# A change to a kernel

A Trainium2 kernel in raw Bass. Each change is traced through the code before it is run; then its result is given, and at the end why.

## The inputs

From the reference program:

~~~python
D_MODEL = 1024
BATCH = 1
SEQ = 256
DEPTH = 2
N_MIXERS = 2
EPS = 1e-6
LRU_WIDTH = 1280
LRU_BLOCKS = 10
LRU_BLOCK_W = LRU_WIDTH // LRU_BLOCKS
LRU_CONV = 4
LRU_C = 8.0
N_HEADS = 16
HEAD_DIM = 64
N_KV = 4
GROUP = N_HEADS // N_KV
N_BRANCH = 3
CMP_BLOCK = 32
CMP_STRIDE = 16
CMP_HIDDEN = 256
SEL_BLOCK = 64
N_SELECT = 8
WINDOW = 512
Q_BLOCK = 64
FORCED_BONUS = 1e4
NEG = -1e30
Q_COLS = N_HEADS * HEAD_DIM
KV_COLS = 2 * N_KV * HEAD_DIM
NSA_IN = Q_COLS + N_BRANCH * KV_COLS + N_BRANCH * N_HEADS
D_FF = 3072
FFN_CONV = 3
GRID_W = 64
CTX_LEN = 256
CONV_W = 512
CONV_K = 31
NA_HEADS = 8
NA_W = NA_HEADS * HEAD_DIM
NA_KH_MAX = 8
NA_KW = 16
NA_QCW = 16
NA_KCW = 32
NA_NCB = GRID_W // NA_QCW
GQA_Q_HEADS = 8
GQA_KV_HEADS = 2
GQA_Q_W = GQA_Q_HEADS * HEAD_DIM
GQA_KV_W = GQA_KV_HEADS * HEAD_DIM
Q_BLOCK_2 = 128
FFN_HIDDEN = ((8 * D_MODEL + 767) // 768) * 256
ROPE_THETA = 10000.0
NEG_2 = -1e30
IN_WIDTH = sum(IN_SPLITS)
_drawn_inputs = setup_inputs
def setup_inputs(seed=0):
    out = dict(first_inputs(seed))
    for name, value in second_inputs(seed + 1).items():
        if name != "x":
            out[name + "_2"] = value
    return out
def setup_inputs(seed=0):
    import zlib
    import numpy as np
    out = dict(_drawn_inputs(seed))
    spreads = {}
    factors = {'lru_gate_b': 3.116,
     'nsa_cmp_b1': 8.0,
     'ffn_conv_b': 3.666,
     'b_mod_2': 4.288,
     'norm1_g_2': 6.2,
     'norm2_g_2': 2.696,
     'conv_b_2': 8.0,
     'conv_ln_g_2': 6.082,
     'conv_ln_b_2': 8.0,
     'na_rpb_2': 8.0,
     'q_norm_g_2': 8.0,
     'k_norm_g_2': 8.0}
    for name, (base, spread) in spreads.items():
        noise = np.random.default_rng([zlib.crc32(name.encode()), seed]).standard_normal(out[name].shape)
        drawn = base * np.exp(spread * noise) if base else spread * noise
        out[name] = __import__('jax').numpy.asarray(drawn.astype(out[name].dtype))
    for name, factor in factors.items():
        out[name] = (out[name] * factor).astype(out[name].dtype)
    return out
~~~

## The kernel

This version passes the check below. Parts that the changes do not touch are left out, as marked.

~~~python
import numpy as np
import concourse.bass as bass
from concourse import mybir
from contextlib import ExitStack
F32 = mybir.dt.float32
F32R = mybir.dt.float32r
ALU = mybir.AluOpType
ACT = mybir.ActivationFunctionType
AX = mybir.AxisListType.X
P = 128
D = 1024
KD = D // P
S = 256
S2 = 2 * S
# ... lines 15 to 21 left out
HEADS = 16
DH = 64
# ... lines 24 to 29 left out
CW = 512
KC = CW // P
# ... lines 32 to 37 left out
TILES = 32
HALF = TILES // 2
SLOTS = 4
JOB = 8
SPLITS = 4
AHEAD = SPLITS - 1
BODIES = 2
# ... lines 45 to 52 left out
    return where
PARAM = columns([
    ("lru_g", KD), ("nsa_g", KD), ("ffn_g", 2 * KD), ("final_g", KD), ("norm1", 2 * KD), ("norm2", 2 * KD),
    ("final2", KD), ("lru_cw", KL * CONV_L), ("lru_cb", KL), ("gate_b", 2 * KL), ("a_param", KL),
    ("ffn_cw", 2 * KF1 * CONV_F), ("ffn_cb", 2 * KF1), ("cmp_b1", 4), ("cmp_pos", 2 * HALF),
    ("b_mod", 2 * 48), ("conv_w", 2 * KC * CONV_K), ("conv_b", 2 * KC), ("ln_g", 2 * KC), ("ln_b", 2 * KC),
# ... lines 59 to 65 stand in the diff
MOD_V = 3
STREAM = [("lru_in", 160, SPLIT), ("lru_gate", 20, DIRECT), ("mod0", TILES * (12 - MOD_V), DIRECT), ("lru_out", 80, DIRECT),
          ("ffn_in0", 384, SPLIT), ("ffn_out0", 192, SPLIT), ("nsa_q", 64, SPLIT), ("nsa_kv", 64, SPLIT),
          ("nsa_v", 32, SPLIT), ("nsa_gate", 8, SPLIT), ("mod0v", 32, VECTOR), ("cmp", 32, DIRECT), ("mod0v", 32, VECTOR), ("cmp", 32, DIRECT),
# ... lines 70 to 76 stand in the diff
        else:
            STREAM += [(f"gates{_l}{_b}", 64, SPLIT)]
        STREAM += [(f"branch{_l}{_b}", 32, DIRECT)]
    STREAM += [(f"out{_l}", 64, SPLIT), (f"mlp_in{_l}a", TILES * HALF_A, SPLIT), (f"mlp_out{_l}a", 16 * HALF_A, SPLIT),
               (f"mlp_in{_l}b", TILES * HALF_B, SPLIT), (f"mlp_out{_l}b", 16 * HALF_B, SPLIT)]
STAGE_HALVES, FIRST_JOB = {}, {}
# ... lines 83 to 100 left out
FIRST_HALF = {n: v[0] for n, v in STAGE_HALVES.items()}
LAST_JOB = {v: j for j, (v, _) in enumerate(JOBS)}
PLACE = {v: HALF_KIND[:v].count(HALF_KIND[v]) for v in range(HALVES)}
DOTS = 8
BANKS = [("lru_in", (5, 5, 5, 5)), ("lru_gate", (3, 3, 2, 2)), ("mod0", (0, 0, 0, 12 - MOD_V)), ("lru_out", (2,) * 4),
         ("ffn_in0", (12,) * 4), ("ffn_out0", (2,) * 4), ("nsa_q", (2,) * 4), ("nsa_kv", (2,) * 4),
# ... lines 107 to 114 stand in the diff
              (f"mlp_in{_l}b", (HALF_B,) * 4), (f"mlp_out{_l}b", (2,) * 4)]
USED, _c = {}, [0, 0, 0, 0]
for _name, _uses in BANKS:
    USED[_name] = list(_c)
    _c = [a + b for a, b in zip(_c, _uses)]
HIDDEN, _c = {}, 0
# ... lines 121 to 123 left out
class Count:
    def __init__(self, base=0):
        self.base, self.k, self.per, self.n = base, 0, 0, None
    def next(self, k=1):
        if self.n is None:
            self.base += k
            return self.base
        self.k += k
        return self.n * self.per + (self.base + self.k)
    def enter(self, per):
        self.per = per
# ... lines 135 to 141 left out
    for c, per in counts:
# ... lines 143 to 161 left out
def attention_jobs(layer=None):
    if layer is None:
        return [("nsa", t, p, q) for t in range(HEADS // 2) for q in range(2) for p in range(2)]
    tiles = (0, 2) if layer == 0 else (0,)
    return [(kind, t, p, q0 + q) for kind in ("gqa", "na") for t in range(4) for q0 in tiles for q in range(2) for p in range(2)]
# ... lines 167 to 182 left out
def used_pair(v, kind, q):
    n = len(key_blocks(kind, q)) * P
    return v.rearrange("p h (b k) -> p (h b) k", b=2)[:, :, 0:n] if kind == "nsa" else v[:, :, 0:n]
def program(nc, wstream, params_in, consts_in, rpb_in, c_in, x_in, out):
    ctx = ExitStack()
    with ctx:
        def sb(name, shape, kind=F32):
            return ctx.enter_context(nc.sbuf_tensor(name, shape, kind))
        def sem(name):
            return ctx.enter_context(nc.semaphore(name))
# ... lines 193 to 201 left out
        eps = sb("eps", [P, 1])
        rs = sb("rs", [P, S2])
        small = sb("small", [P, 320])
# ... lines 205 to 212 left out
        def part(at, *shape):
            n = int(np.prod(shape))
            assert at + n <= ARENA, at + n
            a = arena[:, at:at + n]
            if len(shape) == 2:
                a = a.rearrange("p (a b) -> p a b", b=shape[1])
            if len(shape) == 3:
                a = a.rearrange("p (a b c) -> p a b c", b=shape[1], c=shape[2])
            return a
        def par(name, i=0, n=1):
            return prm[:, PARAM[name] + i:PARAM[name] + i + n]
        def con(name, i, n):
            return cst[:, CONST[name] + i:CONST[name] + i + n]
        ident, rope = (con(n, 0, P) for n in ("ident", "rope"))
# ... lines 227 to 249 left out
        a_rpb = part(2304, 8 * 6, GRID)
        a_y = part(0, KD, S2)
        a_cy = part(5376, KC, S2)
        a_nak, a_nav, a_naq = (part(7424 + 2048 * i, 4, S2) for i in range(3))
        a_sig = part(7424, KD, S2)
        a_c = (part(4096, D), part(15616, D))
# ... lines 256 to 261 stand in the diff
        sq = part(17152, 4, S2)
        scaled = part(17152, 8, S)
        s_cm = small[:, 0:16]
        s_cs = small[:, 16:32]
        s_cr = small[:, 32:48]
        s_max = small[:, 48:56]
# ... lines 268 to 278 stand in the diff
        raw_used = sem("raw_used")
        weights_rounded, weights_ready, weights_used = (sem(n) for n in ("weights_rounded", "weights_ready", "weights_used"))
        pool_written = sem("pool_written")
        params_landed, x_landed, rpb_landed, ctx_landed = sem("params_landed"), sem("x_landed"), sem("rpb_landed"), sem("ctx_landed")
        acc_full = [sem(f"acc_full{b}") for b in range(4)]
        acc_free = [sem(f"acc_free{b}") for b in range(4)]
        squares_ready, sums_ready, root_ready = (sem(n) for n in ("squares_ready", "sums_ready", "root_ready"))
        h_rounded = sem("h_rounded")
        scaled_ready, h_ready = sem("scaled_ready"), sem("h_ready")
        act_tile_ready = sem("act_tile_ready")
        dve_tile_ready = sem("dve_tile_ready")
        silu_ready, mod_turned, mod_taken = sem("silu_ready"), sem("mod_turned"), sem("mod_taken")
        pe_aux_full, pe_aux_free = sem("pe_aux_full"), sem("pe_aux_free")
        operand_ready = sem("operand_ready")
        act_operand_ready = sem("act_operand_ready")
        score_full, score_max, prob_exp, prob_ready = (sem(n) for n in ("score_full", "score_max", "prob_exp", "prob_ready"))
        turned_full, turned_ready, o_full, o_free = (sem(n) for n in ("turned_full", "turned_ready", "o_full", "o_free"))
        dve_step, act_step, pool_step = sem("dve_step"), sem("act_step"), sem("pool_step")
# ... lines 297 to 302 stand in the diff
        rotated, centred = sem("rotated"), sem("centred")
        out_ready, out_stored = sem("out_ready"), sem("out_stored")
        block = ctx.enter_context(nc.Block())
        def split_jobs(one):
            def ahead(stage, g, turn=0):
                job = FIRST_JOB[stage] + g
                per = BODIES * TILES // JOB
                if isinstance(turn, int):
                    job, turn = job + per * turn, 0
                    if job + AHEAD > RUN_LAST[job]:
                        return
                one(job + AHEAD, turn)
# ... lines 315 to 322 left out
        def _(sp):
            sp.dma_start(x[:, :, 0:S], x_in[:, :, 0:S]).then_inc(x_landed, 16)
            def load(v, slot, tiles):
                src = wstream[v:v + 1, :, 0:tiles * P] if isinstance(v, int) else wstream[bass.ds(v, 1), :, 0:tiles * P]
                sp.dma_start(ring[:, slot, 0:tiles * P], src.rearrange("u p n -> (u p) n")).then_inc(landed[slot], 16)
            def free(v, turn):
                o = v - SLOTS
                if HALF_KIND[o] == SPLIT:
                    sp.wait_ge(weights_ready, turn * (SLOTS * HALF // JOB) + (LAST_JOB[o] + 1))
                elif HALF_KIND[o] == DIRECT:
                    sp.wait_ge(raw_used, turn * SLOTS + (PLACE[o] + 1))
                else:
                    sp.wait_ge(mod_summed, turn * SLOTS * DOTS + (PLACE[o] + 1) * DOTS)
# ... lines 336 to 396 left out
        def _(pe):
            state = {"release": None, "closing": None}
            squares, hr, taken = Count(), Count(), Count()
            oper, aoper = Count(), Count()
            jobs_done = Count()
            def mm(*a, **k):
                ins = nc.tensor.matmul(*a, **k)
                if state["release"]:
                    ins.then_inc(state["release"], 1)
                state["release"], state["closing"] = state["closing"], None
                return ins
            def raw(stage, turn=0):
                def tile(t, n=1):
                    half = STAGE_HALVES[stage][t // HALF]
                    if t % HALF == 0:
                        pe.wait_ge(landed[half % SLOTS], turn * 16 + 16 * (half // SLOTS + 1))
# ... lines 413 to 417 left out
            def job(stage, g, n=0):
                j = FIRST_JOB[stage] + g
                pe.wait_ge(weights_ready, n * 4 + (j + 1))
                def tile(t, count=1):
                    return [v[:, j % SPLITS, t * P:(t + count) * P] for v in (w_hi, w_lo)]
                return tile
# ... lines 424 to 432 left out
            def free(stage, b, n):
                pe.wait_ge(acc_free[b], n + USED[stage][b])
            def norm(N):
                for k in range(KD):
                    pe.wait_ge(squares_ready, squares.next())
                    ins = nc.tensor.matmul(psO[:, 0:N], ones[:], sq[:, k % 4, 0:N], start=k == 0, stop=k == KD - 1)
                    if k:
                        ins.then_inc(sums_ready, 1)
# ... lines 441 to 449 stand in the diff
                            pe.wait_ge(h_ready, hr.next(first))
                        ins = product(acc[m][:, 0:N], w(k), h_(k, 0, N), k == 0, k == KD - 1)
                    ins.then_inc(acc_full[m], 1)
# ... lines 453 to 464 stand in the diff
                            free(banks, first_bank + q, 0)
                        left, right = h_(k, q * P, (q + 1) * P), w(k % per * max(width // P, 1), max(width // P, 1))
                        ins = product(acc[first_bank + q][:, 0:width], left, [r[:, 0:width] for r in right], k == 0, k == KD - 1)
                        if k == KD - 1:
                            ins.then_inc(acc_full[first_bank + q], 1)
                job_done()
# ... lines 471 to 490 left out
            def modulation(l):
# ... lines 492 to 495 left out
                for n, j, i in steps(pe, 12 - MOD_V, (taken, 1)):
# ... lines 497 to 501 left out
                    pe.wait_ge(acc_free[3], n + (USED[stage][3] + 1))
                    pe.wait_ge(mod_taken, taken.next())
# ... lines 504 to 506 left out
            def softmax(layer=None):
                jobs = attention_jobs(layer)
                pairs = len(jobs) // 2
                base = jobs_done.base
                for v in range(pairs + 3):
                    if v < pairs:
# ... lines 513 to 516 left out
                        for p in range(2):
                            rows_ = slice(DH * p, DH * p + DH)
                            bank = score_pairs[v % 2][:, p, :]
# ... lines 520 to 529 left out
                    if v >= 4 and v % 2 == 0:
# ... lines 531 to 554 left out
                        for n in range(last + 1):
                            for p in range(2):
                                val, pr, first = terms[p][n]
# ... lines 558 to 601 left out
            for kv in range(2):
                pe.wait_ge(operand_ready, oper.next())
# ... lines 604 to 608 left out
            for m in range(2):
                pe.wait_ge(acc_free[m], USED["cmp"][m] + 1)
# ... lines 611 to 615 left out
            pe.wait_ge(operand_ready, oper.next())
# ... lines 617 to 621 left out
            pe.wait_ge(acc_free[0], USED["cmp2"][0] + 1)
            pe.wait_ge(acc_free[1], USED["cmp2"][1] + 1)
# ... lines 624 to 631 left out
            pe.wait_ge(operand_ready, oper.next(2))
# ... lines 633 to 637 left out
            softmax()
            pe.wait_ge(o_free, jobs_done.base // 4)
            hidden_out("nsa_out", KD, n_q, S, lambda k: None)
            ffn(1)
            def dual(l):
                N = S2 if l == 0 else S
# ... lines 644 to 660 stand in the diff
                        q = 2 * m + e
                        for k in range(KD):
# ... lines 663 to 691 stand in the diff
                    def between(m):
                        if (n, m) == (0, 3):
                            pe.wait_ge(conv_done, KC * (l + 1))
                            for c in range(KC):
                                ins = mm(psT[:, 0:N], ones[:], a_cy[:, c, 0:N], start=c == 0, stop=c == KC - 1)
                            ins.then_inc(pe_aux_full, 1)
                        if (n, m) == (1, 1):
                            for c in range(KC):
                                pe.wait_ge(act_operand_ready, aoper.next())
# ... lines 701 to 703 left out
                for br in range(3):
                    src = (a_naq, a_gq, a_cy)[br]
# ... lines 706 to 708 left out
                    if br == 2:
                        pe.wait_ge(act_operand_ready, aoper.next(KC))
# ... lines 711 to 715 left out
                hidden_out(f"out{l}", KD, [h_hi, h_lo], N, lambda k: pe.wait_ge(h_ready, hr.next()))
                norm(N)
                for p, units in (("a", HALF_A), ("b", HALF_B)):
                    for n, j, i in steps(pe, units, peel=int(p == "a")):
                        first = p == "a" and isinstance(n, int) and n == 0
# ... lines 721 to 727 left out
        def _(act):
            tiles, scaled_c, jobs_done, sums = Count(), Count(), Count(), Count()
            cen = Count()
            def full(stage, b, n):
                act.wait_ge(acc_full[b], n + (USED[stage][b] + 1))
            def freed(stage, b, n):
                act.wait_ge(acc_free[b], n + (USED[stage][b] + 1))
            def go(o, i, f, **k):
                return nc.scalar.activation(o, i, f, **k)
            def root_of(N, bank, width, summed, rows=P):
                act.wait_ge(*summed)
                go(rs[0:rows, 0:N], bank[0:rows, 0:N], ACT.Sqrt, scale=1.0 / width, bias=eps[0:rows, :]).then_inc(root_ready, 1)
# ... lines 740 to 768 left out
            def after(stage):
                return lambda k: freed(stage, k % 4, k // 4)
            def copy(stage, b, n, o, i, func=ACT.Copy, **k):
                full(stage, b, n)
                go(o, i, func, **k).then_inc(acc_free[b], 1)
# ... lines 774 to 796 left out
            for n in range(KL):
                go(l_b[:, n, :], l_r[:, n, :], ACT.Exp, scale=sca[:, 20 + n:21 + n])
                go(l_t[:, n, :], l_r[:, n, :], ACT.Tanh, scale=sca[:, 30 + n:31 + n]).then_inc(act_tile_ready, 1)
                if n % 3 == 2:
                    mod_row(0, n // 3)
            for n in range(KL):
                act.wait_ge(dve_tile_ready, tiles.next())
                go(l_t[:, n, :], l_t[:, n, :], ACT.Sqrt, scale=2.0).then_inc(act_tile_ready, 1)
                if n < 9 - MOD_V:
                    mod_row(0, 3 + n)
            def ffn(l, before):
# ... lines 808 to 810 left out
                for n, j, i in steps(act, 12):
                    ahead(st, 4 * j, i)
                    for e in range(2):
                        ahead(st, 4 * j + 1 + e, i)
                        freed(st, e, n)
                        act.wait_ge(acc_free[2 + e], n + USED[st][2 + e])
                        go(f_gelu[:, e, :], f_conv[:, e, :], ACT.Gelu_apprx_tanh).then_inc(act_tile_ready, 1)
# ... lines 818 to 820 left out
            def softmax(layer=None):
                jobs = attention_jobs(layer)
                pairs = len(jobs) // 2
                base = jobs_done.base
                for v in range(pairs + 4):
                    if 2 <= v < pairs + 2:
# ... lines 827 to 832 left out
                        go(used_pair(pT[:, (2 * u) % 4:(2 * u) % 4 + 2, :], kind, q), used_pair(turn_pair, kind, q), ACT.Copy).then_inc(turned_ready, 1)
                    if v < pairs:
                        kind, t, _, q = jobs[2 * v]
                        act.wait_ge(score_max, base // 2 + v + 1)
                        for p in range(2):
                            j = 2 * v + p
# ... lines 839 to 845 stand in the diff
                        kind, t, _, q = jobs[n]
                        out_ = (base + n) // 4
                        act.wait_ge(o_full, out_ + 1)
                        o = {"nsa": n_q, "na": a_naq, "gqa": a_gq}[kind]
                        go(o[:, t, q * P:(q + 2) * P], out_banks[out_ % 2][:, 0:S], ACT.Copy).then_inc(o_free, 1)
# ... lines 851 to 853 left out
            for s in range(2):
                go(n_c[s], n_c[s], ACT.Silu).then_inc(c_ready, 1)
# ... lines 856 to 875 left out
            for q in range(2):
                act.wait_ge(dve_tile_ready, tiles.next())
                go(s_p[:, q, 0:HEADS * NCMP], s_p[:, q, 0:HEADS * NCMP], ACT.Exp).then_inc(act_tile_ready, 1)
# ... lines 879 to 883 left out
            def dual(l):
                N = S2 if l == 0 else S
                if l == 0:
                    act.wait_ge(ctx_landed, 16)
                    dual_norm(S2, lambda k: act.wait_ge(first_done, k + 1), l, 0)
                else:
                    dual_norm(S2, after("mlp_out0b"), l, 0)
                for n in range(2):
                    for m in range(4):
                        ahead(f"in{l}", 4 * n + m)
                        if m >= 2:
                            e = m - 2
                            act.wait_ge(acc_free[e], USED[f"conv_in{l}"][e] + n)
# ... lines 897 to 927 stand in the diff
                        for m in range(4):
                            ahead(f"gates{l}{br}", 4 * n + m)
                            copy(f"gates{l}{br}", m, n, a_sig[:, 4 * n + m, 0:N], acc[m][:, 0:N], func=ACT.Sigmoid)
                            if (l, br, n, m) == (0, 0, 0, 0):
                                act.wait_ge(c_landed, 64)
                                for s in range(2):
                                    go(a_c[s], a_c[s], ACT.Silu).then_inc(c_ready, 1)
                            if (br, n, m) == (0, 1, 0):
                                for c in range(KC):
                                    act.wait_ge(centred, cen.next())
                                    go(s_p[:, c, 0:N], a_cy[:, c, 0:N], ACT.Square).then_inc(act_operand_ready, 1)
                            if (br, n, m) == (0, 1, 1):
                                root_of(N, psO, CW, (ln_summed, l + 1))
                    if br == 0:
                        for c in range(KC):
                            act.wait_ge(centred, cen.next())
                            go(a_cy[:, c, 0:N], a_cy[:, c, 0:N], ACT.Silu, scale=par("ln_g", l * KC + c),
                               bias=par("ln_b", l * KC + c)).then_inc(act_operand_ready, 1)
                    start_run(f"gates{l}{br + 1}" if br < 2 else f"out{l}")
                for m in range(KD):
                    freed(f"branch{l}2", m % 4, m // 4)
                    go(h_hi[:, m, 0:N], a_y[:, m, 0:N], ACT.Copy).then_inc(h_rounded, 1)
# ... lines 950 to 952 left out
                for p, units in (("a", HALF_A), ("b", HALF_B)):
                    st = f"mlp_in{l}{p}"
                    for n, j, i in steps(act, units):
                        for e in range(2):
                            ahead(st, 4 * j + e, i)
                            act.wait_ge(acc_free[2 + e], n + USED[st][2 + e])
# ... lines 959 to 967 left out
        def _(dve):
            V = nc.vector
            step, roots, at, sums, aux, turn_c, jobs_done, rounded, hn = (Count() for _ in range(9))
            def link(ins):
                ins.then_inc(dve_step, 1)
                dve.wait_ge(dve_step, step.next())
            def full(stage, b, n):
                dve.wait_ge(acc_full[b], n + (USED[stage][b] + 1))
# ... lines 976 to 983 left out
            def h_norm(N, gain, bias=None):
                inverse(N)
                tiles = [(k, s) for k in range(KD) for s in range(N // S)]
# ... lines 987 to 1051 left out
            link(V.tensor_scalar(par("q_g", 0, 2), par("q_g", 0, 2), DH ** -0.5, None, ALU.mult))
# ... lines 1053 to 1105 left out
            def ffn(l):
# ... lines 1107 to 1110 left out
                for n, j, i in steps(dve, 12, (step, 2 * CONV_F - 2), (at, 2)):
                    for e in range(2):
# ... lines 1113 to 1117 left out
                        for d in range(1, CONV_F):
# ... lines 1119 to 1122 left out
                            else:
                                ins.then_inc(acc_free[e], 1)
                    for e in range(2):
                        ahead(st, 4 * j + 2 + e, i)
                        full(st, 2 + e, n)
                        dve.wait_ge(act_tile_ready, at.next())
                        product(f"ffn{l}", n, e, f_prod[:, e, :], f_gelu[:, e, :], acc[2 + e][:, 0:S])
                residual(f"ffn_out{l}", KF1)
            def softmax(layer=None):
                jobs = attention_jobs(layer)
                pairs = len(jobs) // 2
                base = jobs_done.base
                for v in range(pairs + 1):
                    if v < pairs:
# ... lines 1137 to 1147 left out
                            link(ins)
                        if kind == "na" and q < 2:
                            for p in range(2):
                                head = 2 * t + p
                                bias = a_rpb[:, head * 6 + 2 - 2 * q:head * 6 + 6 - 2 * q, :].rearrange("p a b -> p (a b)")
                                sc = score_pairs[v % 2][:, p, 0:S]
# ... lines 1154 to 1161 stand in the diff
                        dve.wait_ge(prob_exp, base + 2 * v)
                        r_ = s_rec[:, i:i + 4] if kind == "nsa" else s_rec[:, i:i + 4:2]
                        link(V.reciprocal(r_, s_sum[:, i:i + 4] if kind == "nsa" else s_sum[:, i:i + 4:2]))
                        if kind == "nsa":
                            g = n_gate[:, q, HEADS:3 * HEADS].rearrange("p (b h) -> p h b", b=2)[:, head_of(kind, t, 0):head_of(kind, t, 1) + 1:GROUP, :]
                            r2 = r_.rearrange("p (h b) -> p h b", b=2)
# ... lines 1168 to 1183 left out
            for m in range(4):
# ... lines 1185 to 1190 left out
                ins.then_inc(acc_free[m], 1)
            for kv in range(2):
                dve.wait_ge(acc_free[2 * kv + 1], USED["nsa_kv"][2 * kv + 1] + 1)
# ... lines 1194 to 1199 left out
                ins.then_inc(operand_ready, 1)
# ... lines 1201 to 1249 left out
            def dual_residual(stage, l, gate, N, chunks):
                for m in range(KD):
# ... lines 1252 to 1257 left out
                    ins.then_inc(acc_free[m % 4], 1)
            def dual_norm(N, which, l):
                h_norm(N, lambda k, s: gn[:, which, s, k:k + 1], lambda k, s: mods[:, l, 24 * which + k, s:s + 1])
            def dual(l):
# ... lines 1262 to 1270 left out
                for n in range(2):
                    ahead(f"in{l}", 4 * n)
                    ahead(f"in{l}", 4 * n + 1)
                    for e in range(2):
                        ahead(f"in{l}", 4 * n + 2 + e)
                        full(f"conv_in{l}", e, n)
                        dve.wait_ge(acc_free[2 + e], USED[f"conv_in{l}"][2 + e] + n + 1)
                        V.tensor_tensor(a_u3[:, 2 * n + e, 0:ns, HALO:HALO + S], acc[e][:, 0:N].rearrange("p (s t) -> p s t", t=S),
                                        s_p[:, e, 0:N].rearrange("p (s t) -> p s t", t=S), ALU.mult).then_inc(acc_free[e], 1)
                for e in range(2):
                    dve.wait_ge(acc_free[e], USED[f"conv_in{l}"][e] + 2)
                cy = a_cy.rearrange("p c (s t) -> p c s t", t=S)
                def conv(c, j):
                    w = prm[:, bass.ds(j + (PARAM["conv_w"] + (l * KC + c) * CONV_K), 1)]
                    return V.scalar_tensor_tensor(out=cy[:, c, 0:ns, :], in0=a_u3[:, c, 0:ns, bass.ds(j, S)], scalar=w, in1=cy[:, c, 0:ns, :],
                                                  op0=ALU.mult, op1=ALU.add)
                for c in range(KC):
                    V.tensor_scalar(cy[:, c, 0:ns, :], a_u3[:, c, 0:ns, 0:S], par("conv_w", (l * KC + c) * CONV_K), par("conv_b", l * KC + c),
                                    ALU.mult, ALU.add).then_inc(dve_step, 1)
                def tap(j):
                    for c in range(KC):
# ... lines 1292 to 1300 stand in the diff
                step.base += (CONV_K - 1) * KC
# ... lines 1302 to 1327 stand in the diff
                    for g in range(8):
                        ahead(f"gates{l}{br}", g)
                        if (br, g) == (0, 4):
                            dve.wait_ge(pe_aux_full, aux.next())
                            link(V.tensor_scalar(rs[:, 0:N], psT[:, 0:N], 1.0 / CW, None, ALU.mult))
                            for c in range(KC):
                                V.tensor_tensor(a_cy[:, c, 0:N], a_cy[:, c, 0:N], rs[:, 0:N], ALU.subtract).then_inc(centred, 1)
                        if (br, g) == (0, 5):
                            inverse(N)
                            for c in range(KC):
                                V.tensor_tensor(a_cy[:, c, 0:N], a_cy[:, c, 0:N], rs[:, 0:N], ALU.mult).then_inc(centred, 1)
# ... lines 1339 to 1342 left out
                    for m in range(KD + 2 * (br == 2)):
# ... lines 1344 to 1347 left out
                        if br == 2 and m >= 2:
                            dve.wait_ge(h_rounded, rounded.next())
# ... lines 1350 to 1353 left out
                        if m < 4:
                            dve.wait_ge(acc_free[m], USED[f"gates{l}{br}"][m] + 2)
                        o, g, a = a_y[:, m, 0:N], a_sig[:, m, 0:N], acc[m % 4][:, 0:N]
                        if br == 0:
                            V.tensor_tensor(o, a, g, ALU.mult).then_inc(acc_free[m % 4], 1)
                        else:
                            link(V.tensor_tensor(s_p[:, m % 2, 0:N], a, g, ALU.mult))
                            V.tensor_tensor(o, o, s_p[:, m % 2, 0:N], ALU.add).then_inc(acc_free[m % 4], 1)
# ... lines 1362 to 1366 left out
                for p, units in (("a", HALF_A), ("b", HALF_B)):
                    st = f"mlp_in{l}{p}"
                    for n, j, i in steps(dve, units):
                        ahead(st, 4 * j, i)
                        ahead(st, 4 * j + 1, i)
                        for e in range(2):
                            ahead(st, 4 * j + 2 + e, i)
                            full(st, 2 + e, n)
                            dve.wait_ge(acc_free[e], n + (USED[st][e] + 1))
# ... lines 1376 to 1379 left out
            norm(S, lambda k: par("final2", k), f_out, out_ready)
def constants():
    c = np.zeros((P, CONST["end"]), np.float32)
    def put(name, a):
        a = a.reshape(P, -1)
# ... lines 1385 to 1391 stand in the diff
            r[i + 16, i] = -1.0
        else:
            r[i - 16, i] = 1.0
    put("rope", r)
    half = DH // 2
    freqs = np.power(np.float32(10000.0), -np.arange(0, half, 2, dtype=np.float32) / half).astype(np.float32)
# ... lines 1398 to 1418 left out
def tiles_of(w):
    k, m = w.shape
    return w.reshape(k // P, P, m // P, P).transpose(2, 0, 1, 3).reshape(-1, P, P)
def rows_of(w):
    k, m = w.shape
    return w.reshape(k // P, P, m // P, P).transpose(0, 2, 1, 3).reshape(-1, P, P)
def pairs(w, half, width=2 * P):
    return [tiles_of(np.concatenate([w[:, i:i + width], w[:, half + i:half + i + width]], axis=1)) for i in range(0, half, width)]
def weight_stream(a):
    out = np.zeros((HALVES, P, HALF, P), np.float32)
    tiles = {name: sum(s[1] for s in STREAM if s[0] == name) for name in STAGE_HALVES}
    def put(name, *parts):
        t = 0
        for part in parts:
            for tile in part:
                out[STAGE_HALVES[name][t // HALF], :, t % HALF, :] = tile
                t += 1
        assert tiles[name] == t, (name, t)
# ... lines 1437 to 1439 left out
    first = 12 - MOD_V
# ... lines 1441 to 1447 left out
    order = [head_of("nsa", t, p) for t in range(HEADS // 2) for p in range(2)]
# ... lines 1449 to 1452 left out
    g = np.zeros((D, P), np.float32)
    g[:, 0:48] = w[:, D + 1536:]
    put("nsa_gate", rows_of(g))
    put("cmp", *[tiles_of(a["nsa_cmp_w1"][0, i]) for i in range(2)])
    put("nsa_out", tiles_of(a["nsa_w_out"][0].reshape(HEADS, DH, D)[order].reshape(D, D)))
    order = [head_of("gqa", t, p) for t in range(4) for p in range(2)]
# ... lines 1459 to 1467 stand in the diff
            put(f"branch{l}{b}", tiles_of(rows))
        put(f"out{l}", tiles_of(a["w_out_2"][l]))
        w = pairs(a["w_ffn_in_2"][l], FF2)
        put(f"mlp_in{l}a", *w[:HALF_A])
        put(f"mlp_in{l}b", *w[HALF_A:])
        put(f"mlp_out{l}a", tiles_of(a["w_ffn_out_2"][l][:HALF_A * 2 * P]))
# ... lines 1474 to 1477 left out
    def put(name, v):
        v = v.reshape(P, -1)
        out[:, PARAM[name]:PARAM[name] + v.shape[1]] = v
# ... lines 1481 to 1495 left out
        put(name, np.concatenate([a[key].T, a[key].T], axis=0))
# ... lines 1497 to 1501 left out
def position_biases(rpb):
    r, qc = np.arange(P) // GRID, np.arange(P) % GRID
    rows = 4 + np.arange(6)[None, :] + (1 - r)[:, None]
# ... lines 1505 to 1525 left out
~~~

## The check

Each version is built for the chip and then run in the instruction-level simulator with its race detector on. The run must end, and the outputs must be finite and agree with the reference within bounds. A version can fail by a data race, a semaphore race, a deadlock, NaN or inf, wrong values, a read of memory that it has not written, or a refusal by the build. The simulator fills memory that was never written with NaN and refuses most reads of bytes that still belong to an earlier tile. The race detector takes semaphore waits and drains, with what follows from them, as order. Queue order serves between TensorE's matmuls and transposes, except in the row-tile case below; on another engine it does not order a compute instruction's write after an earlier compute instruction's read, whatever the distance. It also counts as data races, when nothing orders them, two engines on one PSUM bank and 32-partition quadrant, reads included; two matmuls from different row tiles of one tiling mode into one bank and quadrant; and two Pool instructions in which different Q7 cores both read or both write the same 16 partitions, the cores being counted from each operand's start partition. A wait on an engine's compute instruction covers its earlier compute instructions. Most reads of SBUF or PSUM bytes last written under another tensor's name are refused, padding included.

## Change 1, to the kernel above

~~~diff
--- before.py
+++ after.py
@@ -59,7 +59,7 @@
     ("q_g", 2), ("k_g", 2), ("c", 2 * KD), ("w2k", 2 * P), ("w2v", 2 * DH),
 ])
 CONST = columns([
-    ("ident", P), ("head_sel", 18), ("rope", P), ("cos", S), ("sin", S), ("causal", 2 * S),
+    ("ident", P), ("head_sel", 2), ("rope", P), ("cos", S), ("sin", S), ("causal", 2 * S),
     ("cmp_bias", 2 * HEADS * NCMP), ("cmp_mask", 2 * NCMP), ("na_mask", GRID),
 ])
 SPLIT, DIRECT, VECTOR = "split", "direct", "vector"
@@ -70,7 +70,7 @@
           ("mod0v", TILES * MOD_V - 64, VECTOR), ("nsa_out", 64, DIRECT),
           ("ffn_in1", 384, SPLIT), ("ffn_out1", 192, SPLIT)]
 for _l in range(DEPTH):
-    STREAM += [(f"in{_l}", 192, SPLIT), (f"in_gkv{_l}", 16, SPLIT)]
+    STREAM += [(f"in{_l}", 208, SPLIT)]
     for _b in range(3):
         if _l == 0:
             STREAM += [(f"gates{_l}{_b}", 32, SPLIT), ("mod1", 32, VECTOR), (f"gates{_l}{_b}", 32, SPLIT), ("mod1", 96, VECTOR)]
@@ -107,8 +107,8 @@
          ("nsa_v", (1, 1, 0, 0)), ("nsa_gate", (0, 0, 1, 1)), ("cmp", (1,) * 4),
          ("cmp2", (1, 1, 0, 0)), ("nsa_out", (2,) * 4), ("ffn_in1", (12,) * 4), ("ffn_out1", (2,) * 4)]
 for _l in range(DEPTH):
-    BANKS += [(f"conv_in{_l}", (2,) * 4), (f"naq{_l}", (1,) * 4), (f"nak{_l}", (1,) * 4), (f"nav{_l}", (1,) * 4),
-              (f"gq{_l}", (1,) * 4), (f"gkv{_l}", (1, 0, 1, 1))]
+    BANKS += [(f"conv_in{_l}", (2,) * 4), (f"gq{_l}", (1,) * 4), (f"gkv{_l}", (1, 0, 1, 1)),
+              (f"naq{_l}", (1,) * 4), (f"nak{_l}", (1,) * 4), (f"nav{_l}", (1,) * 4)]
     for _b in range(3):
         BANKS += [(f"gates{_l}{_b}", (2,) * 4), (f"branch{_l}{_b}", (2,) * 4)]
     BANKS += [(f"out{_l}", (2,) * 4), (f"mlp_in{_l}a", (HALF_A,) * 4), (f"mlp_out{_l}a", (2,) * 4),
@@ -256,6 +256,7 @@
         a_gq = part(13568, 4, S2)
         a_gk = part(15616, S2)
         a_gv = part(16640, 4, P)
+        k_sq = part(16128, S2)
         s_p = part(17152, 4, S2)
         n_pT = part(14112, 4, S2)
         a_pT = part(0, 4, S2)
@@ -268,11 +269,12 @@
         s_sum = small[:, 56:64]
         s_rec = small[:, 64:72]
         sca = small[:, 92:132]
+        head_root = small[:, 148:188]
         silc = small[:, 132:148].rearrange("p (k s) -> p k s", s=2)
         banks = ctx.enter_context(nc.psum_tensor("ps", [P, 8, 512], F32))
         ps = [banks[:, i, :] for i in range(8)]
         acc, psS, psT, psO = ps[0:4], ps[4:6], ps[6], ps[7]
-        head_rows, head_factors, head_turns = ps[4], (ps[5], ps[6]), (ps[7], ps[4])
+        head_turns, head_sums, key_factor = (ps[4], ps[5]), ps[6], ps[7]
         score_pairs, turn_pair, out_banks = (banks[:, 4:6, :], banks[:, 2:4, :]), banks[:, 6:8, :], (ps[0], ps[1])
         cmp_banks = (psS, (psT, psO))
         landed = [sem(f"landed{s}") for s in range(SLOTS)]
@@ -297,6 +299,7 @@
         c_landed, c_ready, mod_summed = sem("c_landed"), sem("c_ready"), sem("mod_summed")
         rpb_ready, rpb_place = sem("rpb_ready"), sem("rpb_place")
         head_summed, head_spread, head_turned = sem("head_summed"), sem("head_spread"), sem("head_turned")
+        rope_step = sem("rope_step")
         ones_ready, consts_landed = sem("ones_ready"), sem("consts_landed")
         conv_done, ln_summed = sem("conv_done"), sem("ln_summed")
         decay_ready, pads_ready, first_done = sem("decay_ready"), sem("pads_ready"), sem("first_done")
@@ -441,9 +444,9 @@
                     elif state["release"]:
                         ins.then_inc(state["release"], 1)
                         state["release"] = None
-            def gemm_group(banks, stage, u, n, N=S, first=0, between=None):
+            def gemm_group(banks, stage, u, n, N=S, first=0, between=None, first_job=None):
                 for m in range(4):
-                    w = job(stage, m, u)
+                    w = job(stage, m, u) if first_job is None else job(stage, first_job + m)
                     free(banks, m, n)
                     for k in range(KD):
                         if first and m == 0:
@@ -453,12 +456,14 @@
                     job_done()
                     if between:
                         between(m)
-            def turned_group(banks, first_bank, stage, tiles, width, wait=True):
+            def turned_group(banks, first_bank, stage, tiles, width, after=None):
                 per = JOB * P // width if width > P else KD
                 for k in range(KD):
                     if k % per == 0:
                         if k:
                             job_done()
+                            if after:
+                                after(k // per)
                         w = job(stage[0], stage[1] + k // per)
                     for q in range(tiles):
                         if k == 0:
@@ -644,17 +649,14 @@
                 norm(S2)
                 for n in range(2):
                     gemm_group(f"conv_in{l}", f"in{l}", n, n, first=2 * int(n == 0), N=N)
-                gemm_group(f"naq{l}", f"in{l}", 2, 0, N=N)
-                gemm_group(f"nak{l}", f"in{l}", 3, 0, N=S2)
-                turned_group(f"nav{l}", 0, (f"in{l}", 16), 4, 512)
-                gemm_group(f"gq{l}", f"in{l}", 5, 0, N=N)
-                w = job(f"in_gkv{l}", 0)
+                gemm_group(f"gq{l}", f"in{l}", 2, 0, N=N)
+                w = job(f"in{l}", 12)
                 free(f"gkv{l}", 0, 0)
                 for k in range(KD):
                     ins = product(acc[0][:], w(k), h_(k, 0, S2), k == 0, k == KD - 1)
                 ins.then_inc(acc_full[0], 1)
                 job_done()
-                w = job(f"in_gkv{l}", 1)
+                w = job(f"in{l}", 13)
                 for m in range(2):
                     free(f"gkv{l}", 2 + m, 0)
                     for e in range(2):
@@ -663,29 +665,37 @@
                             ins = product(acc[2 + m][:, e * P:(e + 1) * P], h_(k, q * P, (q + 1) * P), w(k), k == 0, k == KD - 1)
                     ins.then_inc(acc_full[2 + m], 1)
                 job_done()
-                for i, c in enumerate((4, 0, 1, 2, 3)):
-                    n = N if c < 4 else S2
-                    pe.wait_ge(act_operand_ready, aoper.next())
-                    ins = mm(head_rows[0:10, 0:n], con("head_sel", 8 - 2 * c, 10), s_p[:, i % 4, 0:n], start=i == 0, stop=i == 4)
-                    if i:
-                        ins.then_inc(head_summed, 1)
-                pe.wait_ge(operand_ready, oper.next())
-                for c in range(7):
+                def turn(c):
+                    src = a_gq[:, c, :] if c < 4 else a_gk
+                    bank = c if c < 4 else 0
+                    pe.wait_ge(acc_free[bank], USED[f"gq{l}" if c < 4 else f"gkv{l}"][bank] + 1)
                     if c >= 2:
-                        src = a_gq[:, c - 2, :] if c < 6 else a_gk
-                        pe.wait_ge(operand_ready, oper.next())
-                        if c >= 4:
-                            pe.wait_ge(rotated, 5 * l + c - 3)
-                        nc.tensor.matmul(head_turns[c % 2][:, 0:S], rope, src[:, 0:S], start=True, stop=True).then_inc(head_turned, 1)
-                    if c < 5:
-                        n = N if c < 4 else S2
-                        for e in range(2):
-                            row = ident[0:10, 2 * c + e:2 * c + e + 1].broadcast_to([10, DH])
-                            ins = nc.tensor.matmul(head_factors[c % 2][e * DH:(e + 1) * DH, 0:n], row, rs[0:10, 0:n], start=True, stop=True)
-                        ins.then_inc(head_spread, 1)
-                pe.wait_ge(rotated, 5 * (l + 1))
-                pe.wait_ge(acc_free[3], USED[f"gkv{l}"][3] + 1)
-                pe.wait_ge(acc_free[0], USED[f"gkv{l}"][0] + 1)
+                        pe.wait_ge(rotated, 6 * l + c - 1)
+                    nc.tensor.matmul(head_turns[c % 2][:, 0:S], rope, src[:, 0:S], start=True, stop=True).then_inc(head_turned, 1)
+                def head_squares():
+                    for b in range(4):
+                        tok = slice(b * P, (b + 1) * P)
+                        for c in range(4 if b < N // P else 0):
+                            nc.tensor.matmul(head_sums[:, 8 * b + 2 * c:8 * b + 2 * c + 2], s_p[:, c, tok], con("head_sel", 0, 2), start=True, stop=True)
+                        ins = nc.tensor.matmul(head_sums[:, 32 + 2 * b:34 + 2 * b], k_sq[:, tok], con("head_sel", 0, 2), start=True, stop=True)
+                    ins.then_inc(head_summed, 1)
+                def spread_key():
+                    pe.wait_ge(operand_ready, oper.next())
+                    for b in range(4):
+                        for p in range(2):
+                            root = head_root[:, 32 + 2 * b + p:33 + 2 * b + p].broadcast_to([P, DH])
+                            ins = nc.tensor.matmul(key_factor[p * DH:(p + 1) * DH, b * P:(b + 1) * P], root, ident, start=True, stop=True)
+                    ins.then_inc(head_spread, 1)
+                def in_nak(m):
+                    if m == 0:
+                        turn(4)
+                    if m == 1:
+                        head_squares()
+                gemm_group(f"naq{l}", f"in{l}", 14 // 4, 0, N=N, between=turn, first_job=14)
+                gemm_group(f"nak{l}", f"in{l}", 18 // 4, 0, N=S2, between=in_nak, first_job=18)
+                turned_group(f"nav{l}", 0, (f"in{l}", 22), 4, 512, after=lambda j: spread_key() if j == 2 else None)
+                pe.wait_ge(rotated, 6 * (l + 1))
+                pe.wait_ge(acc_free[3], USED[f"nav{l}"][3] + 1)
                 softmax(l)
                 pe.wait_ge(o_free, jobs_done.base // 4)
                 def conv_sums(n):
@@ -839,7 +849,8 @@
                             o, i = (used(w, kind, q) for w in (s_p[:, j % 4, :], score_pairs[v % 2][:, p, :]))
                             for br in range(2 if kind == "nsa" else 1):
                                 c = (j % 4) * 2 + br if kind == "nsa" else (j % 4) * 2
-                                ins = go(o[:, br, :], i[:, br, :], ACT.Exp, bias=s_max[:, c:c + 1], accum_out=s_sum[:, c:c + 1])
+                                factor = {"scale": head_root[:, 8 * q + 2 * t + p:8 * q + 2 * t + p + 1]} if kind == "gqa" else {}
+                                ins = go(o[:, br, :], i[:, br, :], ACT.Exp, bias=s_max[:, c:c + 1], accum_out=s_sum[:, c:c + 1], **factor)
                             ins.then_inc(prob_exp, 1)
                     if v >= 5 and v % 2 == 1:
                         n = 2 * (v - 5)
@@ -897,31 +908,33 @@
                             copy(f"conv_in{l}", m, n, s_p[:, e, 0:N], acc[m][:, 0:N], func=ACT.Sigmoid)
                 for m in range(4):
                     ahead(f"in{l}", 8 + m)
+                    if m < 2:
+                        act.wait_ge(acc_free[m], USED[f"conv_in{l}"][m] + 2)
+                    full(f"gq{l}", m, 0)
+                    go(s_p[:, m, 0:N], acc[m][:, 0:N], ACT.Square)
+                    copy(f"gq{l}", m, 0, a_gq[:, m, 0:N], acc[m][:, 0:N], func=ACT.Identity, scale=par("q_g", l))
+                ahead(f"in{l}", 12)
+                full(f"gkv{l}", 0, 0)
+                go(k_sq, acc[0][:], ACT.Square)
+                copy(f"gkv{l}", 0, 0, a_gk, acc[0][:], func=ACT.Identity, scale=par("k_g", l))
+                ahead(f"in{l}", 13)
+                for m in range(2):
+                    copy(f"gkv{l}", 2 + m, 0, a_gv[:, 2 * m:2 * m + 2, :].rearrange("p a b -> p (a b)"), acc[2 + m][:, 0:2 * P])
+                for m in range(4):
+                    ahead(f"in{l}", 14 + m)
                     copy(f"naq{l}", m, 0, a_naq[:, m, 0:N], acc[m][:, 0:N], scale=DH ** -0.5)
                 for m in range(4):
-                    ahead(f"in{l}", 12 + m)
+                    ahead(f"in{l}", 18 + m)
                     copy(f"nak{l}", m, 0, a_nak[:, m, :], acc[m][:])
+                    if m == 2:
+                        act.wait_ge(head_summed, l + 1)
+                        go(head_root[:, 0:2 * (N // DH)], head_sums[:, 0:2 * (N // DH)], ACT.Sqrt, scale=1.0 / DH, bias=eps[:])
+                        go(head_root[:, 32:40], head_sums[:, 32:40], ACT.Sqrt, scale=1.0 / DH, bias=eps[:]).then_inc(root_ready, 1)
                 for m in range(4):
-                    ahead(f"in{l}", 16 + m)
+                    ahead(f"in{l}", 22 + m)
                 for m in range(4):
                     copy(f"nav{l}", m, 0, a_nav[:, m, :], acc[m][:])
-                for m in range(4):
-                    ahead(f"in{l}", 20 + m)
-                    copy(f"gq{l}", m, 0, a_gq[:, m, 0:N], acc[m][:, 0:N])
-                ahead(f"in_gkv{l}", 0)
-                copy(f"gkv{l}", 0, 0, a_gk, acc[0][:])
-                ahead(f"in_gkv{l}", 1)
-                for m in range(2):
-                    copy(f"gkv{l}", 2 + m, 0, a_gv[:, 2 * m:2 * m + 2, :].rearrange("p a b -> p (a b)"), acc[2 + m][:, 0:2 * P])
-                freed(f"gkv{l}", 3, 0)
                 act.wait_ge(conv_done, KC * (l + 1))
-                for i, c in enumerate((4, 0, 1, 2, 3)):
-                    n = N if c < 4 else S2
-                    src = a_gq[:, c, :] if c < 4 else a_gk
-                    if i == 4:
-                        act.wait_ge(head_summed, 4 * l + 1)
-                    go(s_p[:, i % 4, 0:n], src[:, 0:n], ACT.Square).then_inc(act_operand_ready, 1)
-                root_of(S2, head_rows, DH, (head_summed, 4 * (l + 1)), rows=10)
                 softmax(l)
                 for br in range(3):
                     for n in range(2):
@@ -1154,8 +1167,12 @@
                                 ins = V.tensor_tensor(sc, sc, bias, ALU.add)
                             link(ins)
                         i = (v % 2) * 4
-                        V.tensor_reduce(s_max[:, i:i + 4] if kind == "nsa" else s_max[:, i:i + 4:2], used_pair(score_pairs[v % 2], kind, q),
-                                        AX, ALU.max, negate=True).then_inc(score_max, 1)
+                        top = s_max[:, i:i + 4] if kind == "nsa" else s_max[:, i:i + 4:2]
+                        ins = V.tensor_reduce(top, used_pair(score_pairs[v % 2], kind, q), AX, ALU.max, negate=True)
+                        if kind == "gqa":
+                            link(ins)
+                            ins = V.tensor_tensor(top, top, head_root[:, 8 * q + 2 * t:8 * q + 2 * t + 2], ALU.mult)
+                        ins.then_inc(score_max, 1)
                     if v >= 1:
                         kind, t, _, q = jobs[2 * v - 2]
                         i = ((v - 1) % 2) * 4
@@ -1292,9 +1309,23 @@
                         dve.wait_ge(dve_step, j * KC + (step.base + c - KC + 1))
                         conv(c, j).then_inc(dve_step, 1)
                 per_job = [2, 2, 2, 2, 2, 2, 1, 1]
-                with dve.Fori(0, 2) as i:
+                def rotate(c):
+                    src = (a_gq[:, c, :] if c < 4 else a_gk)[:, 0:S]
+                    dve.wait_ge(head_turned, 5 * l + c + 1)
+                    V.tensor_tensor(rs[:, 0:S], head_turns[c % 2][:, 0:S], con("sin", 0, S), ALU.mult)
+                    V.tensor_tensor(src, src, con("cos", 0, S), ALU.mult).then_inc(rope_step, 1)
+                    dve.wait_ge(rope_step, 5 * l + c + 1)
+                    V.tensor_tensor(src, src, rs[:, 0:S], ALU.add).then_inc(rotated, 1)
+                    dve.wait_ge(rotated, 6 * l + c + 1)
+                for i in range(2):
                     for g in range(8):
-                        ahead(f"in{l}", 8 + g, i)
+                        ahead(f"in{l}", 8 * i + 8 + g)
+                        if i == 1 and 1 <= g <= 5:
+                            rotate(g - 1)
+                        if (i, g) == (1, 6):
+                            dve.wait_ge(root_ready, roots.next())
+                            V.reciprocal(head_root[:, 0:2 * (N // DH)], head_root[:, 0:2 * (N // DH)])
+                            V.reciprocal(head_root[:, 32:40], head_root[:, 32:40]).then_inc(operand_ready, 1)
                         for t in range(per_job[g]):
                             tap(i * sum(per_job) + (sum(per_job[:g]) + t + 1))
                 tap(CONV_K - 2)
@@ -1302,26 +1333,11 @@
                 dve.wait_ge(dve_step, step.base)
                 for c in range(KC):
                     conv(c, CONV_K - 1).then_inc(conv_done, 1)
-                for g in range(2):
-                    ahead(f"in_gkv{l}", g)
+                for g in range(24, 26):
+                    ahead(f"in{l}", g)
                 dve.wait_ge(conv_done, KC * (l + 1))
-                dve.wait_ge(root_ready, roots.next())
-                V.reciprocal(rs[0:10, :], rs[0:10, :]).then_inc(operand_ready, 1)
-                for c in range(6):
-                    if c < 5:
-                        n = N if c < 4 else S2
-                        src = (a_gq[:, c, :] if c < 4 else a_gk)[:, 0:n]
-                        dve.wait_ge(head_spread, 5 * l + c + 1)
-                        V.scalar_tensor_tensor(out=src, in0=src, scalar=par("q_g" if c < 4 else "k_g", l), in1=head_factors[c % 2][:, 0:n],
-                                               op0=ALU.mult, op1=ALU.mult).then_inc(operand_ready, 1)
-                    if c:
-                        src = (a_gq[:, c - 1, :] if c < 5 else a_gk)[:, 0:S]
-                        dve.wait_ge(head_turned, 5 * l + c)
-                        V.tensor_tensor(s_p[:, 3, 0:S], head_turns[(c - 1) % 2][:, 0:S], con("sin", 0, S), ALU.mult).then_inc(dve_step, 1)
-                        link(V.tensor_tensor(src, src, con("cos", 0, S), ALU.mult))
-                        dve.wait_ge(dve_step, step.next())
-                        V.tensor_tensor(src, src, s_p[:, 3, 0:S], ALU.add).then_inc(rotated, 1)
-                        dve.wait_ge(rotated, 5 * l + c)
+                dve.wait_ge(head_spread, l + 1)
+                V.tensor_tensor(a_gk, a_gk, key_factor[:], ALU.mult).then_inc(rotated, 1)
                 softmax(l)
                 for br in range(3):
                     st = f"branch{l}{br}"
@@ -1385,7 +1401,7 @@
         c[:, CONST[name]:CONST[name] + a.shape[1]] = a
     put("ident", np.eye(P))
     p = np.arange(P)
-    put("head_sel", (p[:, None] // DH == np.arange(18)[None, :] - 8).astype(np.float32))
+    put("head_sel", (p[:, None] // DH == np.arange(2)[None, :]).astype(np.float32))
     r = np.zeros((P, P))
     for i in range(P):
         if i % 32 < 16:
@@ -1459,9 +1475,8 @@
     for l in range(DEPTH):
         w = a["w_in_2"][l]
         o = np.cumsum([0, 1024, 512, 512, 512, 512, 128, 128, 3072])
-        put(f"in{l}", *pairs(w[:, 0:1024], 512), tiles_of(w[:, o[1]:o[2]]), tiles_of(w[:, o[2]:o[3]]), rows_of(w[:, o[3]:o[4]]),
-            tiles_of(w[:, o[4]:o[5]].reshape(D, 8, DH)[:, order].reshape(D, CW)))
-        put(f"in_gkv{l}", tiles_of(w[:, o[5]:o[6]]), rows_of(w[:, o[6]:o[7]]))
+        put(f"in{l}", *pairs(w[:, 0:1024], 512), tiles_of(w[:, o[4]:o[5]].reshape(D, 8, DH)[:, order].reshape(D, CW)),
+            tiles_of(w[:, o[5]:o[6]]), rows_of(w[:, o[6]:o[7]]), tiles_of(w[:, o[1]:o[2]]), tiles_of(w[:, o[2]:o[3]]), rows_of(w[:, o[3]:o[4]]))
         for b, (name, at) in enumerate((("w_na_out_2", 1), ("w_gqa_out_2", 2), ("w_conv_out_2", 0))):
             put(f"gates{l}{b}", tiles_of(w[:, o[7] + at * D:o[7] + (at + 1) * D]))
             rows = a[name][l].reshape(8, DH, D)[order].reshape(CW, D) if name == "w_gqa_out_2" else a[name][l]
~~~

### Trace

1. The hunks in order.
 - `CONST`: "head_sel" shrinks from 18 columns to 2.
 - `STREAM`: `in{l}` has 208 tiles and `in_gkv` is gone.
 - `BANKS`: gq and gkv come before naq, nak, nav.
 - New `k_sq` at arena 16128, `head_root = small[:, 148:188]`, and names on ps[4..7].
 - New semaphore `rope_step`.
 - `gemm_group` gains `first_job`; `turned_group` gains `after`.
 - PE: `turn`, `head_squares`, `spread_key` sit between the jobs.
 - ACT: Exp takes a `scale`; Squares come from PSUM; two Sqrts write `head_root`.
 - DVE: the maximum is multiplied by `head_root`; `rotate` and the reciprocals sit among the taps.
 - Host side: `head_sel` and the `in{l}` weight order.

2. Stream. 208 tiles / 8 = 26 jobs, the former 24 + 2. PE takes jobs 0-7, 8-11 (gq), 12, 13, 14-17 (naq), 18-21 (nak), 22-25 (nav, with `per = 8*128//512 = 2`). ACT calls `ahead` for the same 26. DVE covers `8*i+8+g`, which is 8..23, then `range(24, 26)`. The packing is pairs (128 tiles), 32, 8, 8, 32, 32, 32 in that order, and sums to 272 only if pairs holds 128 tiles. Is pairs 128? The slice has 1024 columns and 1024 rows, which is 8*8 = 64 tiles, so the sum is 64+32+16+96 = 208. The correct pair count is 64, and the packing agrees.

3. Arena. `a_gk` ends at 16128, `k_sq` ends at 16640, and `a_gv` begins there. `s_p` begins at 17152. `a_c[1]` overlaps `k_sq`, but it overlapped `a_gk` already and is used in the gates, after softmax has consumed the keys. The lines that load it are left out.

4. Can ACT's Squares overwrite live `s_p`? For m < 2, `act.wait_ge(acc_free[m], USED[...][m] + 2)` waits for DVE's second conv multiply, which read `s_p[:, e]`. Slots 2 and 3 shared arena space with the norm's `sq` and `scaled`; PE's gq products, awaited through `full`, follow the norm and the h_ready waits. This is ordered on the printed lines.

5. PE reads of the squares. `turn(c)` waits `acc_free[bank]` for gq (c < 4) and gkv bank 0 (c = 4). Each increment is on the Identity copy that follows its Square, and a wait on an engine's compute instruction covers its earlier compute instructions. `head_squares` runs after `turn(4)`, so `s_p` and `k_sq` are written. Softmax overwrites `s_p` only after ACT's `head_summed` wait.

6. Can `rotate` and the splits deadlock? For l = 0, `turn(2)` waits rotated 1. That comes from DVE at (1, 1), after `ahead` 17, which splits job 20 into the slot of job 16. PE finishes job 16 before `turn(2)`, so this advances. `turn(3)` needs rotated 2, at g = 2 after split 21, whose slot needs job 17: done. `turn(4)` needs rotated 3, at g = 3 after split 22, whose slot needs job 18: done. At g = 6, split 25 needs job 21, then `root_ready`, which needs `head_squares` after job 19. `spread_key` comes after job 23 and waits for that reciprocal. No cycle appears.

7. Is `rotate` ordered on DVE? The product into `rs` precedes the cos multiply, and the wait on `rope_step` at 5*l+c+1 covers both. The add increments `rotated` and is awaited at 6*l+c+1. Five rotations and one key scaling make 6 per layer, matching `6 * (l + 1)`. PE reuses `head_turns[c % 2]` only after rotation c-2.

8. PSUM. `head_sums` is ps[6], read by ACT after `head_summed`. `key_factor` is ps[7], read by DVE after `head_spread`. Before softmax, PE waits `rotated` for all and `acc_free[3]` of nav, which comes after the Sqrts on ACT. No shared bank is left unordered. Per the Trainium skill's PSUM page only TensorE, ScalarE and VectorE may touch PSUM, and those are the ones used.

9. Arithmetic of the factor. Squares precede the gain, and the factor per token and head commutes with the rotation. The key factor matmul gives `root[tok]` through `ident`. For queries, Exp uses `scale * score - max * scale`, which is consistent if `head_root` holds the reciprocal root.

10. Extents of `head_root`. PE writes `head_sums[:, 8*b+2*c : 8*b+2*c+2]` for b below N // P and c below 4. For l = 0, N = 512, so b = 0..3 and columns 0..31 are filled, with keys at 32..39. ACT then runs `go(head_root[:, 0:2 * (N // DH)], head_sums[:, 0:2 * (N // DH)], ACT.Sqrt, ...)`. With DH = 64 that is 2 * 8 = 16 columns, 0..15. The second Sqrt writes 32..39. For l = 1, N = 256 gives 2 * 4 = 8 columns, while blocks 0 and 1 need 16.

11. Does another line fill columns 16..31? DVE's reciprocals use the same `0:2 * (N // DH)` and `32:40`. No other printed line writes `head_root`. So small columns 164..179 get no value from this stage.

12. Are they read? `attention_jobs(0)` has `tiles = (0, 2)` and q0 + q for gqa, so q reaches 2 and 3. The maximum reads `head_root[:, 8 * q + 2 * t:8 * q + 2 * t + 2]`: q = 0, t = 0 reads 0:2; q = 1, t = 3 reads 14:16, both written. With tile order t then q0, the third pair (t = 0, q = 2) reads 16:18, columns nobody wrote. Exp reads the same ones as its scale.

13. Could earlier bytes lie there? The printed slices of `small` are 0:72, 92:132 and 132:148. No printed user goes beyond 148. A writer in left-out lines cannot be excluded; it would leave stale finite values instead, and wrong attention weights. Layer 1 would then read layer 0's reciprocals for block 1.

14. Forecast. Order, banks and job counts close. The short extent is met on every schedule, at the third gqa pair of the first dual layer: DVE multiplies the maximum by `head_root` columns 16:18, which nothing printed has written. A read of unwritten memory should be the first failure; wrong values are the alternative if a hidden line once wrote that part of `small`.

Verdict before the run: it reads memory that it has not written, or goes out of bounds (chance of passing: 3 in 100).

### Result

The version deadlocked.

~~~text
DeadlockException: Deadlock detected!
simulate(): machine quiescent with 15 timeline(s) still parked — deadlock:
  Core 0: ACT waits for PE, PE waits for DVE, DVE waits for ACT.
  The program has branches, so an instruction said to be still to come may never run.
  Core 0: ACT is stuck at I-13369 (Activation, kernel.py:746): weights_used (Sem107) is 201 and must be >= 202. PE I-5638 (Matmult, kernel.py:406) would add 1, but comes 2 instructions after I-5635, where PE is stuck; 199 more instructions would add to it.
  Core 0: PE is stuck at I-5635 (Matmult, kernel.py:674): rotated (Sem163) is 0 and must be >= 1. DVE I-16748 (TensorTensor, kernel.py:1318) would add 1, but comes 3 instruc
~~~

## Trying a fix

ACT needs `weights_used` 202 and has 201; PE needs `rotated` 1 and has 0. The tail naming DVE's instruction is cut. `job_done` is left out; likely it only sets `state["release"]`, which the next `mm` delivers. `turn` calls `nc.tensor.matmul` directly, so job 16's release is still pending when `turn(2)` waits. DVE runs `ahead` 17 before `rotate(0)`; that splits job 20 into job 16's slot and, likely, needs ACT's rounding first. The change set this off by putting `rotate(g - 1)` after `ahead`. Rotating first asks only for job 19, whose slot job 15's release frees during job 16; each later turn gains the same job. `spread_key` needs job 21's slot, already released. Step 10's short `head_root` extents remain: sixteen columns for 32, mended in both places.

~~~diff
--- before.py
+++ after.py
@@ -929,5 +929,5 @@
                     if m == 2:
                         act.wait_ge(head_summed, l + 1)
-                        go(head_root[:, 0:2 * (N // DH)], head_sums[:, 0:2 * (N // DH)], ACT.Sqrt, scale=1.0 / DH, bias=eps[:])
+                        go(head_root[:, 0:8 * (N // P)], head_sums[:, 0:8 * (N // P)], ACT.Sqrt, scale=1.0 / DH, bias=eps[:])
                         go(head_root[:, 32:40], head_sums[:, 32:40], ACT.Sqrt, scale=1.0 / DH, bias=eps[:]).then_inc(root_ready, 1)
                 for m in range(4):
@@ -1320,10 +1320,10 @@
                 for i in range(2):
                     for g in range(8):
-                        ahead(f"in{l}", 8 * i + 8 + g)
                         if i == 1 and 1 <= g <= 5:
                             rotate(g - 1)
+                        ahead(f"in{l}", 8 * i + 8 + g)
                         if (i, g) == (1, 6):
                             dve.wait_ge(root_ready, roots.next())
-                            V.reciprocal(head_root[:, 0:2 * (N // DH)], head_root[:, 0:2 * (N // DH)])
+                            V.reciprocal(head_root[:, 0:8 * (N // P)], head_root[:, 0:8 * (N // P)])
                             V.reciprocal(head_root[:, 32:40], head_root[:, 32:40]).then_inc(operand_ready, 1)
                         for t in range(per_job[g]):
~~~

Before `rotate(c)` DVE now needs job 19 + c, in the slot of job 15 + c, released by the first product of job 16 + c, ahead of `turn(c + 2)`. No wait points back. The extents become 32 columns in layer 0 and 16 in layer 1, and stop below the keys at 32. The risk is a left-out user of `small` past 148, or a race that the deadlock hid; neither shows on printed lines. Chance of passing: 77 in 100.

The patched version passed the check.

The pass confirms that the rotation moved ahead of the split breaks the cycle; it was not run on a chip. It is a cure: splits at g = 1 to 5 now come behind a rotation, and the change is kept. Moving each `turn` on PE one job later would be another place (not run). No run tested the wider extents alone. What `job_done` sets and ACT's rounding were guesses at left-out lines, marked likely; the message bears out the links they served: DVE waits for ACT, ACT is parked on `weights_used`, and the matmul that would raise it comes two instructions after the one where PE waits for `rotated`.

## Why change 1 failed

The rule comes from the code and the message: a wait cannot be met when what it needs depends on an increment later on its own queue. Before the change, PE's waits for `rotated` came after the last product of the `in` and `in_gkv` jobs, and DVE split those jobs before it rotated, so no split of theirs stood behind these waits. The second fault's rule: the extents written must together cover every column read later. The waits are real, so a chip would hang too (not run); the Trainium skill's page on debugging hangs lists unsatisfiable semaphore waits as a cause.

The trace in hindsight. Step 6 went wrong. It wrote "PE finishes job 16 before `turn(2)`, so this advances", and so treated finished matmuls as a released slot. Where the `weights_used` increment is attached was not checked, although the printed `mm` shows a release added on a later matmul.

The same error stands in the next two links. Split 21 needs job 17's release, which rides past `turn(3)`, and split 22 needs job 18's, past `turn(4)`; both would block in turn (not run). The step's closing "No cycle appears" is false for the same reason.

Steps 10 to 12 found a second fault in the code, and their arithmetic holds, but the attention that reads those columns comes after the deadlock, so it could not be met first. Step 14 was therefore false as to order in "Order, banks and job counts close" and where it forecast the unwritten read as the first failure, met on every schedule. The patched version does not have the second fault: its Sqrt and its reciprocal run over `0:8 * (N // P)`. No run met that fault alone.

To carry over. When a wait is inserted between jobs on a queue whose buffer releases are attached to later instructions, locate the instruction that carries the release, and check that what the wait needs does not depend on it.
